# A change to a kernel

A Trainium2 kernel in raw Bass. Each change is traced through the code before it is run; then its result is given, and at the end why.

## The inputs

From the reference program:

~~~python
D_MODEL = 1024
BATCH = 1
SEQ = 256
DEPTH = 2
HG_HEADS = 4
HG_KDIM = 128
HG_VDIM = 128
HG_CHUNK = 64
ATT_GROUPS = ((128, 1), (512, 4), (2048, 16))
N_GROUPS = 3
ATT_HEADS = 4
ATT_DIM = 128
ROPE_THETA = 500000.0
ROPE_DIM = ATT_DIM // 4
D_FF = 4 * D_MODEL
EPS = 1e-6
HG_QK_W = HG_HEADS * HG_KDIM
HG_V_W = HG_HEADS * HG_VDIM
ATT_W = ATT_HEADS * ATT_DIM
ATT_QKV_W = 3 * N_GROUPS * ATT_W
SPLITS = (HG_QK_W, HG_QK_W, HG_V_W, HG_V_W, ATT_QKV_W, D_MODEL, D_MODEL)
N_IN = HG_QK_W + HG_QK_W + HG_V_W + HG_V_W + ATT_QKV_W + D_MODEL + D_MODEL
PLE_DIM = 256
HEAD_DIM = 64
DIFF_HEADS = 4
DIFF_QK = 2 * HEAD_DIM
DIFF_V = 2 * HEAD_DIM
FOX_HEADS = 4
FOX_DIM = HEAD_DIM
RET_HEADS = 4
RET_DIM = HEAD_DIM
WA = DIFF_HEADS * DIFF_V
WB = FOX_HEADS * FOX_DIM
WC = RET_HEADS * RET_DIM
MIX_WIDTH = WA + WB + WC
IN_SIZES = (DIFF_HEADS * DIFF_QK, DIFF_HEADS * DIFF_QK, WA, WB, WB, WB, FOX_HEADS, WC, WC, WC, WC)
IN_COLS = sum(IN_SIZES)
Q_BLOCK = 128
RET_CHUNK = 128
def setup_inputs(seed=0):
    out = dict(first_inputs(seed))
    for name, value in second_inputs(seed + 1).items():
        if name != "x":
            out[name + "_2"] = value
    return out
def setup_inputs(seed=0):
    import zlib
    import numpy as np
    out = dict(_drawn_inputs(seed))
    spreads = {}
    factors = {'ple_norm_2': 3.126, 'norm1_g': 3.14, 'hg_norm_g': 2.84, 'lambda_q2_2': 4.423}
    for name, (base, spread) in spreads.items():
        noise = np.random.default_rng([zlib.crc32(name.encode()), seed]).standard_normal(out[name].shape)
        drawn = base * np.exp(spread * noise) if base else spread * noise
        out[name] = __import__('jax').numpy.asarray(drawn.astype(out[name].dtype))
    for name, factor in factors.items():
        out[name] = (out[name] * factor).astype(out[name].dtype)
    return out
~~~

## The kernel

This version passes the check below. Parts that the changes do not touch are left out, as marked.

~~~python
import numpy as np
import concourse.bass as bass
from concourse import mybir
from contextlib import ExitStack
F32 = mybir.dt.float32
F32R = mybir.dt.float32r
BF16 = mybir.dt.bfloat16
I8 = mybir.dt.int8
U32 = mybir.dt.uint32
ALU = mybir.AluOpType
ACT = mybir.ActivationFunctionType
AX = mybir.AxisListType
P = 128
T = 2
D = 1024
EPS = 1e-6
RAW = 5
WR = 3
LAM_INIT = [0.8 - 0.6 * float(np.exp(-0.3 * i)) for i in range(2)]
FF2, FE, NE = 2816, 3584, 8
A0 = 2048
LEVELS = [0, 1, 2, 4, 8, 16, 32, 64]
class Eng:
    def __init__(self, e, sem):
        self.e, self.sem, self.n, self.seen = e, sem, 0, {}
    def at(self, *toks):
        for tok in toks:
            if tok is None:
                continue
            key, sem, val = tok
            if self.seen.get(key, 0) < val:
                self.seen[key] = val
                self.e.wait_ge(sem, val)
        return self.e
    def i(self, ins):
        ins.then_inc(self.sem, 1)
        self.n += 1
        return (self.sem.name, self.sem, self.n)
    @property
    def last(self):
        return (self.sem.name, self.sem, self.n) if self.n else None
def plan(dr):
    out = []
    def rows(w, kp, c0, n):
        return w[kp * 512:kp * 512 + 512, c0:c0 + n].rearrange("(k p) n -> p k n", p=P)
    def up(key, w, c0, n, K=D):
        for kp in range(K // 512):
            out.append(((key, kp), rows(w, kp, c0, n), 4, n))
    def down(key, w, r0, K):
        for kp in range(K // 256):
            out.append(((key, kp), w[r0 + kp * 256:r0 + kp * 256 + 256, :].rearrange("(k p) n -> p k n", p=P), 2, D))
    def mlp(key, gate, upw, dn, F):
        ng = -(-F // 512)
        for n in range(ng + 1):
            w = min(512, F - n * 512)
            if n < ng:
                if gate is not None:
                    up((key, "g", n), gate, n * 512, w)
                up((key, "u", n), upw, n * 512, w)
            if n:
                down((key, "d", n - 1), dn, (n - 1) * 512, min(512, F - (n - 1) * 512))
# ... lines 62 to 70 left out
    for l in range(2):
# ... lines 72 to 74 left out
        for n in range(2):
            up(("out2", l, n), dr["w_out_2"][l], n * 512, 512)
        if l == 0:
            mlp(("m2", 0), dr["dense_w_gate_2"][0], dr["dense_w_up_2"][0], dr["dense_w_down_2"][0], FF2)
        else:
            for e in range(NE):
                mlp(("moe", e), dr["moe_w_gate_2"][0, e], dr["moe_w_up_2"][0, e], dr["moe_w_down_2"][0, e], FE)
        down(("pp", l), dr["ple_proj_2"][l], 0, 256)
        for n in range(2):
            up(("pg", l, n), dr["ple_gate_2"][l], n * 512, 512)
    return out
def program(nc, dr, cf, cb, ci, out):
    ctx = ExitStack()
    with ctx:
        def sb(name, shape, dt=F32):
            return ctx.enter_context(nc.sbuf_tensor(name, shape, dt))
        def sem(name):
            return ctx.enter_context(nc.semaphore(name))
        PS = ctx.enter_context(nc.psum_tensor("PS", [P, 8, 512], F32))
        raw = sb("raw", [P, RAW, 2048])
        WH = sb("WH", [P, WR, 2048], F32R)
        WL = sb("WL", [P, WR, 2048], F32R)
        XTH = sb("XTH", [P, 8, 256], F32R)
        XTL = sb("XTL", [P, 8, 256], F32R)
        HTH = sb("HTH", [P, 4, 256], F32R)
        HTL = sb("HTL", [P, 4, 256], F32R)
        RTH = sb("RTH", [P, 8, 8], F32R)
        RTL = sb("RTL", [P, 8, 8], F32R)
        X = sb("X", [P, T, D])
        XN = sb("XN", [P, T, D])
        AR = sb("AR", [P, 16384])
        CF = sb("CF", [P, cf.shape[1]])
        CB = sb("CB", [P, cb.shape[1]], BF16)
        CI = sb("CI", [P, ci.shape[1]], I8)
        G = sb("G", [P, 128])
        GR = sb("GR", [P, 128])
        sm = sb("sm", [P, 256])
        RT = sb("RT", [P, 64])
        LQ = sb("LQ", [P, 2, 4, 64])
        BF = sb("BF", [P, 2, 4])
        idx = sb("idx", [P, 2, 8], U32)
        PE = Eng(nc.tensor, sem("s_pe"))
        V = Eng(nc.vector, sem("s_v"))
        S = Eng(nc.scalar, sem("s_s"))
        GP = Eng(nc.gpsimd, sem("s_g"))
        SP = Eng(nc.sync, sem("s_sp"))
        ident = CF[:, 0:128]
        tri = CF[:, 128:256]
        ones = CF[:, 256:384]
        ropeA = CF[:, 384:448].rearrange("p (t d) -> p t d", t=2)
        ropeB = CF[:, 448:512].rearrange("p (t d) -> p t d", t=2)
        rotA = CF[:, 512:640].rearrange("p (t d) -> p t d", t=2)
        rotB = CF[:, 640:768].rearrange("p (t d) -> p t d", t=2)
        iota8 = CF[:, 768:776]
        RD = CF[:, 776:776 + 1024].rearrange("p (h t) -> p h t", h=4)
        mask1 = [CB[:, 0:384].rearrange("p (g k) -> p g k", g=3), CB[:, 384:1152].rearrange("p (g k) -> p g k", g=3)]
        mask2 = [CB[:, 0:128], CB[:, 1152:1408]]
        hmask = [CI[:, i * 128:(i + 1) * 128] for i in range(8)]
        def small(name, pairs):
            s = sem(name)
            for a, b in pairs:
                nc.sync.dma_start(a, b).then_inc(s, 16)
            return (name, s, 16 * len(pairs))
        ld_x = small("ld_x", [(X[:, :, :], dr["x"][0].rearrange("(t p) d -> p t d", p=P))])
        rows, pairs = {}, []
        def grow(key, ap, n):
            k = sum(v[1] for v in rows.values())
            rows[key] = (k, n)
            pairs.append((GR[k:k + n, :], ap.rearrange("(c p) -> c p", p=P)))
# ... lines 144 to 153 left out
        NG = sum(v[1] for v in rows.values())
        ld_c = small("ld_c", [(CF[:, :], cf), (AR[:, 1024:2432], cb), (AR[:, 0:1024], ci)])
        ld_g = small("ld_g", pairs)
        PIECES = plan(dr)
        dsem = [sem(f"ld_w{i}") for i in range(RAW)]
        raw_free = [[] for _ in range(RAW)]
        loaded, split_tok, pe_done = [], [], []
        def load():
            i = len(loaded)
            if i >= len(PIECES):
                return
            _, src, nb, n = PIECES[i]
            s = i % RAW
            SP.at(*raw_free[s])
            nc.sync.dma_start(raw[:, s, 0:nb * n].rearrange("p (k n) -> p k n", k=nb), src).then_inc(dsem[s], 16)
            loaded.append((f"ld_w{s}", dsem[s], 16 * (i // RAW + 1)))
        def split():
# ... lines 171 to 182 left out
        for _ in range(RAW):
            load()
        bg = []
        def tick():
            for g in list(bg):
                try:
                    next(g)
                except StopIteration:
                    bg.remove(g)
        def drain():
            while bg:
                tick()
        def take(key):
            i = len(pe_done)
            assert PIECES[i][0] == key, (PIECES[i][0], key)
            while len(split_tok) < min(i + WR, len(PIECES)):
                split()
            PE.at(split_tok[i])
            _, _, nb, n = PIECES[i]
            w = i % WR
            return [f[:, w, 0:nb * n].rearrange("p (k n) -> p k n", k=nb) for f in (WH, WL)]
        bank_free = [[] for _ in range(8)]
        def mm3(o, lh, ll, rh, rl, start, stop):
            nc.tensor.matmul(o, lh, rh, start=start, stop=False, skip_group_check=True)
            nc.tensor.matmul(o, lh, rl, start=False, stop=False, skip_group_check=True)
            return nc.tensor.matmul(o, ll, rh, start=False, stop=stop, skip_group_check=True)
        def up(key, n, ready, K=D, k0=0, banks=(4, 5), mid=None):
            nk = K // 512
            toks = [None, None]
            PE.at(*ready)
            for kp in range(nk):
                wh, wl = take((key, kp))
                for t in range(T):
                    if kp == 0:
                        PE.at(*bank_free[banks[t]])
                    for k in range(4):
                        kk = k0 + kp * 4 + k
                        last = mm3(PS[:, banks[t], 0:n], XTH[:, kk, t * P:t * P + P], XTL[:, kk, t * P:t * P + P],
                                   wh[:, k, :], wl[:, k, :], kp == 0 and k == 0, kp == nk - 1 and k == 3)
                    if kp == nk - 1 or t == 1:
                        toks[t] = PE.i(last)
                pe_done.append(PE.last)
                if kp < nk - 1:
                    if mid is not None:
                        mid()
                    tick()
            return toks
        def down(key, K, lh, ll, ready, first, final):
            PE.at(*ready)
            if first:
                PE.at(*bank_free[0], *bank_free[1], *bank_free[2], *bank_free[3])
            nk = K // 256
            for kp in range(nk):
                wh, wl = take((key, kp))
                for t in range(T):
                    for j in range(2):
                        for k in range(2):
                            kk = kp * 2 + k
                            last = mm3(PS[:, 2 * t + j, :], lh[:, kk, t * P:t * P + P], ll[:, kk, t * P:t * P + P],
                                       wh[:, k, j * 512:j * 512 + 512], wl[:, k, j * 512:j * 512 + 512],
                                       first and kk == 0, final and kk == 2 * nk - 1)
                pe_done.append(PE.i(last))
                tick()
            return PE.last
# ... lines 247 to 249 left out
        bank_free[7] = [g_all]
        S.at(ld_c)
        V.i(V.at(ld_c).tensor_copy(CB[:, :], AR[:, 1024:2432]))
        ci_tok = V.i(V.at(ld_c).tensor_copy(CI[:, :], AR[:, 0:1024]))
        def gc(key, c=0, n=1):
            return G[:, rows[key][0] + c:rows[key][0] + c + n]
        LB = sm[:, 0:4]
        OMB = sm[:, 4:8]
# ... lines 258 to 268 left out
        def rstd(xready, xn_free):
            a = None
            for t in range(T):
                a = S.i(S.at(*xready, *xn_free, V.last).activation(XN[:, t, :], X[:, t, :], ACT.Square,
                                                                   accum_out=ss[:, t:t + 1]))
            a = V.i(V.at(a).tensor_scalar(rs, ss, 1.0 / D, EPS, ALU.mult, ALU.add))
            a = S.i(S.at(a).activation(rs, rs, ACT.Sqrt))
            return V.i(V.at(a).reciprocal(rs, rs))
        def to_xt(src, ready, gains, c0=0, nch=8, dst=None):
            dh, dl = dst if dst is not None else (XTH, XTL)
            wr = []
# ... lines 280 to 307 left out
            return [wr[-2], wr[-1], tp]
        def norm_t(key, xready, xn_free):
            r = rstd(xready, xn_free)
            for t in range(T):
                a = V.i(V.at(r).tensor_scalar(XN[:, t, :], X[:, t, :], rs[:, t:t + 1], None, ALU.mult))
            return to_xt(XN, [a], [gc(key, c) for c in range(8)])
        def block_norm(gain_dram, name, dst, xready, xn_free):
            gb = AR[:, 0:1024]
            s = sem(name)
            SP.at(*xready, PE.last, V.last, S.last)
            nc.sync.dma_start(gb, gain_dram.partition_broadcast(P)).then_inc(s, 16)
            r = rstd(xready, xn_free)
            for t in range(T):
                a = V.i(V.at(r, (name, s, 16)).scalar_tensor_tensor(
                    out=dst[:, t, :], in0=X[:, t, :], scalar=rs[:, t:t + 1], in1=gb, op0=ALU.mult, op1=ALU.mult))
            return a
        HM = AR[:, 15360:16384].rearrange("p (t n) -> p t n", t=2)
        def mlp(key, gated, F, ready, comb=None, first=True, final=True):
            ng = -(-F // 512)
            hm_tok = ht_tok = None
            tr_last = [None]
            for n in range(ng + 1):
                w = min(512, F - n * 512)
                state = {}
                def turn(n=n):
                    wp = min(512, F - (n - 1) * 512)
                    toks = []
                    pd = PE.last
                    for r in range(wp // 256):
                        b = 6 + r
                        PE.at(*hm_tok, *bank_free[b])
                        for c in range(2):
                            for t in range(T):
                                last = nc.tensor.transpose(PS[:, b, c * 256 + t * P:c * 256 + t * P + P],
                                                           HM[:, t, (2 * r + c) * P:(2 * r + c) * P + P], ident)
                        tp = PE.i(last)
                        pv = PS[:, b, :].rearrange("p (c m) -> p c m", c=2)
                        a = S.i(S.at(tp, pd).copy(HTH[:, 2 * r:2 * r + 2, :], pv))
                        v = V.i(V.at(a, tp, pd).tensor_tensor(HTL[:, 2 * r:2 * r + 2, :], pv,
                                                              HTH[:, 2 * r:2 * r + 2, :].bitcast(F32), ALU.subtract))
                        bank_free[b] = [a, v]
                        toks += [a, v]
                    state["ht"] = toks
                    tr_last[0] = PE.last
# ... lines 352 to 391 left out
            return d
        def add_x(tok):
            r = []
            for t in range(T):
                for j in range(2):
                    v = V.i(V.at(tok).tensor_tensor(X[:, t, j * 512:j * 512 + 512], PS[:, 2 * t + j, :],
                                                    X[:, t, j * 512:j * 512 + 512], ALU.add))
                    bank_free[2 * t + j] = [v]
            return v
        def out_proj(key, ready):
            for n in range(2):
                tk = up((key[0], key[1], n), 512, ready)
                for t in range(T):
                    v = V.i(V.at(tk[t]).tensor_tensor(X[:, t, n * 512:n * 512 + 512], PS[:, 4 + t, :],
                                                      X[:, t, n * 512:n * 512 + 512], ALU.add))
                    bank_free[4 + t] = [v]
                tick()
            return v
        QT = AR[:, 0:3072].rearrange("p (g h m) -> p g h m", g=3, h=4)
        KT = AR[:, 3072:6144].rearrange("p (g h m) -> p g h m", g=3, h=4)
        VV = AR[:, 6144:9216].rearrange("p (t g n) -> p t g n", t=2, g=3)
        GG = AR[:, 9216:10240].rearrange("p (t n) -> p t n", t=2)
        VH = AR[:, 6144:7168].rearrange("p (t n) -> p t n", t=2)
        SG = AR[:, 7168:8192]
        TOT = AR[:, 8192:9216]
        HQ = AR[:, 10240:11264]
        HK = AR[:, 11264:12288]
        ATT = AR[:, 12288:13312].rearrange("p (a m) -> p a m", a=8)
        ATX = AR[:, 13312:13824].rearrange("p (h m) -> p h m", h=4)
        TT = AR[:, 13824:14336]
        ZT = AR[:, 14336:15360].rearrange("p (t n) -> p t n", t=2)
        RP = AR[:, 15360:15872].rearrange("p (t x) -> p t x", t=2)
        ZB = AR[:, 10240:12288].rearrange("p (t n) -> p t n", t=2)
        SC = AR[:, 12288:13824].rearrange("p (b n) -> p b n", b=2)
        PT = AR[:, 13824:15360].rearrange("p (b n) -> p b n", b=2)
        OA = AR[:, 15360:16384].rearrange("p (t n) -> p t n", t=2)
        def turn_heads(src, ready, np_=P, nh=4, wd=P):
            toks = []
            for b in range(nh // 2):
                PE.at(*ready, *bank_free[6 + b])
                for c in range(2):
                    for t in range(T):
                        last = nc.tensor.transpose(PS[0:wd, 6 + b, c * 256 + t * P:c * 256 + t * P + P],
                                                   src(t, 2 * b + c), ident)
                toks.append(PE.i(last))
            return toks
# ... lines 438 to 515 left out
            def sA(i):
                q = tasks[i]
                PE.at(*q["ready"], *bank_free[0], *bank_free[1])
                for o, lh, rh in q["scores"]:
                    last = nc.tensor.matmul(o, lh, rh, start=True, stop=True)
                st[i]["s"] = PE.i(last)
# ... lines 522 to 527 left out
                    v = V.i(nc.vector.scalar_tensor_tensor(out=dst, in0=ps, scalar=q["scale"], in1=mk,
                                                           op0=ALU.mult, op1=ALU.add))
# ... lines 530 to 560 left out
            def sE(i):
                q, b = tasks[i], i % 2
                PE.at(*st[i]["ev"], *bank_free[q["obank"]] if q["ofirst"] else [])
                PE.at(*st[i]["ev"])
                for o, chunks in q["pv"]:
                    for j, (c, v) in enumerate(chunks):
                        last = nc.tensor.matmul(o, PT[:, b, c * P:c * P + P], v, start=(j == 0), stop=(j == len(chunks) - 1))
                st[i]["pv"] = PE.i(last)
                if q["after"] is not None:
                    q["after"](st[i]["pv"], st[i]["e"])
# ... lines 571 to 581 left out
        ar_free = [ci_tok]
        for l in range(2):
# ... lines 584 to 587 left out
            def qk1(which, g, tk):
# ... lines 589 to 598 left out
                for t in range(T):
                    A = ropeA[:, t, :].unsqueeze(1).to_broadcast([P, 4, 32])
                    B = ropeB[:, t, :].unsqueeze(1).to_broadcast([P, 4, 32])
# ... lines 602 to 614 left out
                yield
            def hq(which, tk):
                for t in range(T):
                    a = S.i(S.at(tk[t], ztr[0], *ar_free).copy(ZT[:, t, :], PS[:, 4 + t, :]))
# ... lines 619 to 644 left out
                yield
            def plain(dst, tk, fn, wait=()):
                for t in range(T):
                    if fn is None:
                        a = S.i(S.at(tk[t], *wait).copy(dst(t), PS[:, 4 + t, :]))
                    else:
                        a = S.i(S.at(tk[t], *wait).activation(dst(t), PS[:, 4 + t, :], fn))
                    bank_free[4 + t] = [a]
                return a
            for g in range(17):
# ... lines 655 to 675 left out
                if g == 12:
# ... lines 677 to 680 left out
                    for t in range(T):
                        nk = (t + 1) * P
                        for h in range(4):
# ... lines 684 to 691 left out
                            def mask(s2, t=t, nk=nk):
                                if t == 0:
                                    return [(s2, PS[:, 0, 0:384], CB[:, 0:384])]
                                return [(s2[:, 0:512], PS[:, 0, :], CB[:, 384:896]),
                                        (s2[:, 512:768], PS[:, 1, 0:256], CB[:, 896:1152])]
                            chunks = [(gg * (t + 1) + kc, VV[:, kc, gg, h * P:h * P + P])
                                      for gg in range(3) for kc in range(t + 1)]
                            def after(pv, e, t=t, h=h):
                                if h < 3:
                                    return
                                rden = sm[:, 72 + 4 * t:76 + 4 * t]
                                v = V.i(V.at(e, V.last).reciprocal(rden, sm[:, 64 + 4 * t:68 + 4 * t]))
                                v = V.i(V.at(v, pv, *st["done"]).tensor_tensor(
                                    OA[:, t, :].rearrange("p (h m) -> p h m", h=4),
                                    PS[:, 2 + t, :].rearrange("p (h m) -> p h m", h=4),
                                    rden.unsqueeze(2).to_broadcast([P, 4, P]), ALU.mult))
                                bank_free[2 + t] = [v]
                                st["oa"] = v
# ... lines 710 to 744 left out
        v = block_norm(dr["final_norm_g"], "ld_f1", X, xr, xn_free)
        xr = [v]
        s_m = sem("ld_m")
        nld = 0
        for l in range(2):
            for j, nm in enumerate(("lambda_q1_2", "lambda_k1_2", "lambda_q2_2", "lambda_k2_2")):
                nc.sync.dma_start(LQ[:, l, j, :], dr[nm][l].partition_broadcast(P)).then_inc(s_m, 16)
                nld += 16
            nc.sync.dma_start(BF[:, l, :], dr["b_forget_2"][l].partition_broadcast(P)).then_inc(s_m, 16)
            nld += 16
        nc.sync.dma_start(RT[:, :].rearrange("p (c e) -> p c e", c=8),
                          dr["router_2"][0].rearrange("(c p) e -> p c e", p=P)).then_inc(s_m, 16)
        ld_m = ("ld_m", s_m, nld + 16)
        NLAM = sm[:, 80:82]
# ... lines 759 to 770 left out
        rt_tok = V.i(V.at(ra).tensor_tensor(RTL[:, :, :], RT[:, :].rearrange("p (c e) -> p c e", c=8),
                                            RTH[:, :, :].bitcast(F32), ALU.subtract))
        ar_free = [v, S.last, PE.last]
        def a2(o, n, **k):
            return AR[:, o:o + n]
        QAT = a2(0, 1024).rearrange("p (c m) -> p c m", c=4)
        KAT = a2(1024, 1024).rearrange("p (c m) -> p c m", c=4)
        VA = a2(2048, 1024).rearrange("p (t n) -> p t n", t=2)
        QB = a2(3072, 528).rearrange("p (t h d) -> p t h d", t=2, h=4)
        KB = a2(3600, 528).rearrange("p (t h d) -> p t h d", t=2, h=4)
        QBT = a2(4128, 1024).rearrange("p (h m) -> p h m", h=4)
        KBT = a2(5152, 1024).rearrange("p (h m) -> p h m", h=4)
        VB = a2(6176, 512).rearrange("p (t n) -> p t n", t=2)
        QKC = a2(6688, 1024).rearrange("p (c m) -> p c m", c=4)
        VC = a2(7712, 512).rearrange("p (t n) -> p t n", t=2)
        GC = a2(8224, 512).rearrange("p (t n) -> p t n", t=2)
        RA = a2(8736, 1536).rearrange("p (h n) -> p h n", h=4)
        SQ = a2(10272, 512)
        LF = sm[:, 88:136]
        MIX = XN
        for l in range(2):
# ... lines 792 to 795 left out
            def qk_a(dst, tk, name, rot=False):
# ... lines 797 to 800 left out
                if rot:
                    for t in range(T):
# ... lines 803 to 805 left out
                        A = rotA[:, t, :].unsqueeze(1).to_broadcast([P, 8, 64])
                        B = rotB[:, t, :].unsqueeze(1).to_broadcast([P, 8, 64])
# ... lines 808 to 886 left out
                        def mask(s2, nk=nk, t=t):
                            if kind == "diff":
                                return [(s2[:, j * nk:j * nk + nk], PS[:, j, 0:nk], mask2[t]) for j in range(2)]
                            m = mask2[t].unsqueeze(1).to_broadcast([P, 2, nk])
                            return [(s2.rearrange("p (a k) -> p a k", a=2),
                                     PS[:, 0, 0:2 * nk].rearrange("p (a k) -> p a k", a=2), m)]
# ... lines 893 to 964 left out
            def chain(*gens):
                for g in gens:
                    yield from g()
# ... lines 968 to 988 left out
            def seq():
                yield from soft2("diff", [ztr[0], V.last, S.last])
                yield from soft2("fox", [PE.last, V.last, S.last])
                yield from diff_norm()
# ... lines 993 to 1007 left out
            if l == 0:
                d = mlp(("m2", 0), True, FF2, xt)
            else:
                combs = []
                for t in range(T):
                    PE.at(rt_tok, *xt, *bank_free[7])
                    for k in range(8):
                        last = mm3(PS[:, 7, 8 * t:8 * t + 8], XTH[:, k, t * P:t * P + P], XTL[:, k, t * P:t * P + P],
                                   RTH[:, k, :], RTL[:, k, :], k == 0, k == 7)
                    tk = PE.i(last)
                    lg, mx, gt = sm[:, 152:160], sm[:, 160:168], sm[:, 168:176]
                    f8, oh = sm[:, 176:184], sm[:, 184:192]
                    cm = sm[:, 192 + 8 * t:200 + 8 * t]
                    v = V.i(V.at(tk, V.last).tensor_copy(lg, PS[:, 7, 8 * t:8 * t + 8]))
                    bank_free[7] = [v]
                    v = V.i(V.at(v).max(mx, lg))
                    v = V.i(V.at(v).max_index(idx[:, t, :], mx, lg))
                    v = V.i(V.at(v).tensor_copy(f8, idx[:, t, :]))
                    v = V.i(V.at(v).tensor_tensor(gt[:, 0:1], mx[:, 1:2], mx[:, 0:1], ALU.subtract))
                    a = S.i(S.at(v).activation(gt[:, 1:2], gt[:, 0:1], ACT.Exp))
                    v = V.i(V.at(a).tensor_scalar(gt[:, 2:3], gt[:, 1:2], 1.0, None, ALU.add))
                    v = V.i(V.at(v).reciprocal(gt[:, 2:3], gt[:, 2:3]))
                    v = V.i(V.at(v).tensor_tensor(gt[:, 3:4], gt[:, 1:2], gt[:, 2:3], ALU.mult))
                    v = V.i(V.at(v).tensor_scalar(cm, iota8, f8[:, 0:1], gt[:, 2:3], ALU.is_equal, ALU.mult))
                    v = V.i(V.at(v).tensor_scalar(oh, iota8, f8[:, 1:2], gt[:, 3:4], ALU.is_equal, ALU.mult))
                    v = V.i(V.at(v).tensor_tensor(cm, cm, oh, ALU.add))
                    combs.append(cm)
                V.at(v)
                for e in range(NE):
                    d = mlp(("moe", e), True, FE, xt, comb=[c[:, e:e + 1] for c in combs],
                            first=e == 0, final=e == NE - 1)
            v = add_x(d)
            xt = norm_t(("pn", l), [v], [xt[2]])
            PP = AR[:, 0:512].rearrange("p (t n) -> p t n", t=2)
            SGT = AR[:, 2048:4096].rearrange("p (t n) -> p t n", t=2)
            s_p = sem(f"ld_p{l}")
            SP.at(PE.last, V.last, S.last)
            nc.sync.dma_start(PP, dr["p_2"][l, 0].rearrange("(t p) n -> p t n", p=P)).then_inc(s_p, 16)
            pt = to_xt(PP, [(f"ld_p{l}", s_p, 16)], [None] * 2, 0, 2, dst=(HTH, HTL))
            d = down(("pp", l), 256, HTH, HTL, pt, True, True)
# ... lines 1048 to 1061 left out
        SP.at(v)
        nc.sync.dma_start(out[0].rearrange("(t p) d -> p t d", p=P), XN[:, :, :]).then_inc(s_o, 16)
        nc.sync.wait_ge(s_o, 16)
def constants():
    i = np.arange(128)
    cf = np.zeros((128, 776 + 1024), np.float32)
    cf[:, 0:128] = np.eye(128)
    cf[:, 128:256] = i[:, None] <= i[None, :]
    cf[:, 256:384] = 1.0
    pos = np.arange(256, dtype=np.float32)
    f1 = (np.float32(500000.0) ** (-np.arange(0, 32, 2, dtype=np.float32) / np.float32(32))).astype(np.float32)
    a1 = (pos[:, None] * f1[None, :]).astype(np.float32).astype(np.float64)
    f2 = (np.float32(10000.0) ** (-np.arange(32, dtype=np.float32) / np.float32(32))).astype(np.float32)
    a2 = (pos[:, None] * f2[None, :]).astype(np.float32).astype(np.float64)
    for o, w, ang in ((384, 32, a1), (512, 64, a2)):
        A = np.concatenate([np.cos(ang), np.cos(ang)], 1).astype(np.float32).reshape(2, 128, w)
        B = np.concatenate([-np.sin(ang), np.sin(ang)], 1).astype(np.float32).reshape(2, 128, w)
        cf[:, o:o + 2 * w] = A.transpose(1, 0, 2).reshape(128, 2 * w)
        cf[:, o + 2 * w:o + 4 * w] = B.transpose(1, 0, 2).reshape(128, 2 * w)
    cf[:, 768:776] = np.arange(8)
    lg = np.log1p(-np.exp2(-5.0 - np.arange(4)))
    d = np.arange(256)[None, :] - i[:, None]
    for h in range(4):
        cf[:, 776 + 256 * h:776 + 256 * h + 256] = np.where(d >= 0, np.exp(np.maximum(d, 0) * lg[h]), 0.0) * 0.125
    neg = -1e30
    cb = np.zeros((128, 1408), np.float32)
    for t in range(2):
        q = t * 128 + i[:, None]
        k = np.arange((t + 1) * 128)[None, :]
        for g, (w, dil) in enumerate(((128, 1), (512, 4), (2048, 16))):
            ok = (k <= q) & (q - k <= w) & ((q - k) % dil == 0)
            o = g * 128 if t == 0 else 384 + g * 256
            cb[:, o:o + (t + 1) * 128] = np.where(ok, 0.0, neg)
    cb[:, 1152:1408] = np.where(np.arange(256)[None, :] <= 128 + i[:, None], 0.0, neg)
    ci = np.zeros((128, 1024), np.float32)
    s, t = i[:, None], i[None, :]
    for li, m in enumerate(LEVELS):
        if m == 0:
            ok = s == t
        else:
            ok = (s // (2 * m) == t // (2 * m)) & ((s // m) % 2 == 0) & ((t // m) % 2 == 1)
        ci[:, li * 128:li * 128 + 128] = ok
    return cf, cb, ci
_INS = ["x", "norm1_g", "w_in", "hg_lower_bounds", "hg_norm_g", "w_branch_a", "w_branch_b", "w_out", "norm2_g", "w_up",
# ... lines 1106 to 1109 left out
def kernel(**inputs):
# ... lines 1111 to 1113 left out
    arrays, dr = {}, {}
    for name in _INS:
        a = np.ascontiguousarray(inputs[name])
        arrays[f"in_{name}"] = a
        dr[name] = nc.dram_tensor(f"in_{name}", a.shape, mybir.dt.from_np(a.dtype), kind="ExternalInput").ap()
    cs = []
    for name, a in zip(("cf", "cb", "ci"), constants()):
        arrays[f"const_{name}"] = a
        cs.append(nc.dram_tensor(f"const_{name}", a.shape, mybir.dt.from_np(a.dtype), kind="ExternalInput").ap())
    o = nc.dram_tensor("out_0", (1, 256, 1024), F32, kind="ExternalOutput").ap()
# ... lines 1124 to 1127 left out
~~~

## The check

Each version is built for the chip and then run in the instruction-level simulator with its race detector on. The run must end, and the outputs must be finite and agree with the reference within bounds. A version can fail by a data race, a semaphore race, a deadlock, NaN or inf, wrong values, a read of memory that it has not written, or a refusal by the build. The simulator fills memory that was never written with NaN and refuses most reads of bytes that still belong to an earlier tile.

## Change 1, to the kernel above

~~~diff
--- before.py
+++ after.py
@@ -77,8 +77,15 @@
         if l == 0:
             mlp(("m2", 0), dr["dense_w_gate_2"][0], dr["dense_w_up_2"][0], dr["dense_w_down_2"][0], FF2)
         else:
-            for e in range(NE):
-                mlp(("moe", e), dr["moe_w_gate_2"][0, e], dr["moe_w_up_2"][0, e], dr["moe_w_down_2"][0, e], FE)
+            gr = [(e, n) for e in range(NE) for n in range(FE // 512)]
+            for i in range(len(gr) + 1):
+                if i < len(gr):
+                    e, n = gr[i]
+                    up(("moe", "g", e, n), dr["moe_w_gate_2"][0, e], n * 512, 512)
+                    up(("moe", "u", e, n), dr["moe_w_up_2"][0, e], n * 512, 512)
+                if i:
+                    e, n = gr[i - 1]
+                    down(("moe", "d", e, n), dr["moe_w_down_2"][0, e], n * 512, 512)
         down(("pp", l), dr["ple_proj_2"][l], 0, 256)
         for n in range(2):
             up(("pg", l, n), dr["ple_gate_2"][l], n * 512, 512)
@@ -110,8 +117,10 @@
         GR = sb("GR", [P, 128])
         sm = sb("sm", [P, 256])
         RT = sb("RT", [P, 64])
-        LQ = sb("LQ", [P, 2, 4, 64])
+        LQ = AR[:, 8192:8704].rearrange("p (l j d) -> p l j d", l=2, j=4)
         BF = sb("BF", [P, 2, 4])
+        sm2 = sb("sm2", [P, 64])
+        CNT = sb("CNT", [P, 1], mybir.dt.int32)
         idx = sb("idx", [P, 2, 8], U32)
         PE = Eng(nc.tensor, sem("s_pe"))
         V = Eng(nc.vector, sem("s_v"))
@@ -125,7 +134,7 @@
         ropeB = CF[:, 448:512].rearrange("p (t d) -> p t d", t=2)
         rotA = CF[:, 512:640].rearrange("p (t d) -> p t d", t=2)
         rotB = CF[:, 640:768].rearrange("p (t d) -> p t d", t=2)
-        iota8 = CF[:, 768:776]
+        iota = CF[:, 1800:1928]
         RD = CF[:, 776:776 + 1024].rearrange("p (h t) -> p h t", h=4)
         mask1 = [CB[:, 0:384].rearrange("p (g k) -> p g k", g=3), CB[:, 384:1152].rearrange("p (g k) -> p g k", g=3)]
         mask2 = [CB[:, 0:128], CB[:, 1152:1408]]
@@ -407,6 +416,275 @@
                     bank_free[4 + t] = [v]
                 tick()
             return v
+        SEL = sm2[:, 0:16]
+        SLOT = sm2[:, 16:32]
+        SLOT2 = sm2[:, 32:48]
+        COMB = sm2[:, 48:64]
+        def moe(xt):
+            for t in range(T):
+                PE.at(rt_tok, *xt, *bank_free[7])
+                for k in range(8):
+                    last = mm3(PS[:, 7, 8 * t:8 * t + 8], XTH[:, k, t * P:t * P + P], XTL[:, k, t * P:t * P + P],
+                               RTH[:, k, :], RTL[:, k, :], k == 0, k == 7)
+                tk = PE.i(last)
+                lg, mx, gt = sm[:, 152:160], sm[:, 160:168], sm[:, 168:176]
+                f8, oh = sm[:, 176:184], sm[:, 184:192]
+                cm, sel = COMB[:, 8 * t:8 * t + 8], SEL[:, 8 * t:8 * t + 8]
+                v = V.i(V.at(tk, V.last).tensor_copy(lg, PS[:, 7, 8 * t:8 * t + 8]))
+                bank_free[7] = [v]
+                v = V.i(V.at(v).max(mx, lg))
+                v = V.i(V.at(v).max_index(idx[:, t, :], mx, lg))
+                v = V.i(V.at(v).tensor_copy(f8, idx[:, t, :]))
+                v = V.i(V.at(v).tensor_tensor(gt[:, 0:1], mx[:, 1:2], mx[:, 0:1], ALU.subtract))
+                a = S.i(S.at(v).activation(gt[:, 1:2], gt[:, 0:1], ACT.Exp))
+                v = V.i(V.at(a).tensor_scalar(gt[:, 2:3], gt[:, 1:2], 1.0, None, ALU.add))
+                v = V.i(V.at(v).reciprocal(gt[:, 2:3], gt[:, 2:3]))
+                v = V.i(V.at(v).tensor_tensor(gt[:, 3:4], gt[:, 1:2], gt[:, 2:3], ALU.mult))
+                V.i(V.at(v).tensor_scalar(sel, iota[:, 0:8], f8[:, 0:1], None, ALU.is_equal))
+                v = V.i(V.at(v).tensor_scalar(oh, iota[:, 0:8], f8[:, 1:2], None, ALU.is_equal))
+                V.i(V.at(v).tensor_scalar(cm, sel, gt[:, 2:3], None, ALU.mult))
+                v = V.i(V.at(v).tensor_tensor(sel, sel, oh, ALU.add))
+                v = V.i(V.at(v).scalar_tensor_tensor(out=cm, in0=oh, scalar=gt[:, 3:4], in1=cm, op0=ALU.mult, op1=ALU.add))
+            PE.at(v)
+            nc.tensor.matmul(PS[:, 7, 0:8], tri, SEL[:, 0:8], start=True, stop=True)
+            nc.tensor.matmul(PS[:, 7, 8:16], ones, SEL[:, 0:8], start=True, stop=False)
+            nc.tensor.matmul(PS[:, 7, 8:16], tri, SEL[:, 8:16], start=False, stop=True)
+            nc.tensor.matmul(PS[:, 7, 16:24], ones, SEL[:, 0:8], start=True, stop=False)
+            tk = PE.i(nc.tensor.matmul(PS[:, 7, 16:24], ones, SEL[:, 8:16], start=False, stop=True))
+            v = V.i(V.at(tk).tensor_tensor(SLOT, PS[:, 7, 0:16], SEL, ALU.mult))
+            v = V.i(V.at(v).tensor_scalar(SLOT, SLOT, -1.0, None, ALU.add))
+            V.i(V.at(v).tensor_scalar(SLOT2, SLOT, -128.0, None, ALU.add))
+            v = V.i(V.at(v).tensor_reduce(sm[:, 184:185], PS[:, 7, 16:24], AX.X, ALU.max))
+            bank_free[7] = [v]
+            cnt_tok = slot_tok = V.i(V.at(v).tensor_copy(CNT[:, :], sm[:, 184:185]))
+            nfg = [gc(("nf", 1), c) for c in range(8)]
+            GPM = AR[:, 0:512].rearrange("p (b t j) -> p b t j", b=2, t=2)
+            PCM = AR[:, 512:1024].rearrange("p (b t j) -> p b t j", b=2, t=2)
+            PTM = AR[:, 1024:1536].rearrange("p (b m) -> p b m", b=2)
+            YE = AR[:, 1536:2560]
+            HX = AR[:, 15360:16384].rearrange("p (b n) -> p b n", b=2)
+            xg, ptm, up_last, sc_last = {}, {}, {}, {}
+            def select(g, pc, slot, e, wait):
+                for t in range(T):
+                    k = 8 * t + e
+                    V.i(V.at(*wait).tensor_scalar(g[:, t, :], iota, slot[:, k:k + 1], None, ALU.is_equal))
+                    v = V.i(nc.vector.tensor_scalar(pc[:, t, :], iota, slot[:, k:k + 1], COMB[:, k:k + 1],
+                                                    ALU.is_equal, ALU.mult))
+                return v
+            def prep(e):
+                b = e % 2
+                sl = slice(b * P, b * P + P)
+                v = select(GPM[:, b], PCM[:, b], SLOT, e, [slot_tok, *ar_free, up_last.get(e - 2)])
+                yield
+                wr = []
+                for half, bank in enumerate((7, 3)):
+                    PE.at(v, *bank_free[bank])
+                    for c in range(4):
+                        cc = 4 * half + c
+                        for t in range(T):
+                            last = nc.tensor.matmul(PS[:, bank, c * P:c * P + P], XN[:, t, cc * P:cc * P + P],
+                                                    GPM[:, b, t, :], start=t == 0, stop=t == 1)
+                    tk = PE.i(last)
+                    for c in range(4):
+                        cc = 4 * half + c
+                        a = S.i(S.at(tk, up_last.get(e - 2)).activation(XTH[:, cc, sl], PS[:, bank, c * P:c * P + P], ACT.Copy,
+                                                     scale=nfg[cc]))
+                    for c in range(4):
+                        cc = 4 * half + c
+                        w = V.i(V.at(a, tk, up_last.get(e - 2)).scalar_tensor_tensor(
+                            out=XTL[:, cc, sl], in0=PS[:, bank, c * P:c * P + P], scalar=nfg[cc],
+                            in1=XTH[:, cc, sl].bitcast(F32), op0=ALU.mult, op1=ALU.subtract))
+                    bank_free[bank] = [w]
+                    wr += [a, w]
+                xg[e] = wr
+                yield
+                PE.at(v, *bank_free[7])
+                for t in range(T):
+                    last = nc.tensor.transpose(PS[:, 7, t * P:t * P + P], PCM[:, b, t, :], ident)
+                tk = PE.i(last)
+                w = V.i(V.at(tk, sc_last.get(e - 2)).tensor_copy(PTM[:, b, :], PS[:, 7, 0:256]))
+                bank_free[7] = [w]
+                ptm[e] = w
+                yield
+            def up1(key, e, bank, mid=None):
+                sl = slice((e % 2) * P, (e % 2) * P + P)
+                PE.at(*xg[e])
+                for kp in range(2):
+                    wh, wl = take((key, kp))
+                    if kp == 0:
+                        PE.at(*bank_free[bank])
+                    for k in range(4):
+                        last = mm3(PS[:, bank, :], XTH[:, 4 * kp + k, sl], XTL[:, 4 * kp + k, sl], wh[:, k, :], wl[:, k, :],
+                                   kp + k == 0, kp == 1 and k == 3)
+                    pe_done.append(PE.i(last))
+                    if kp == 0 and mid is not None:
+                        mid()
+                    tick()
+                return PE.last
+            def put_back(e, d):
+                a = S.i(S.at(d, sc_last.get(e - 1)).copy(YE[:, 0:512], PS[:, 0, :]))
+                v = V.i(V.at(d, sc_last.get(e - 1)).tensor_copy(YE[:, 512:1024], PS[:, 1, :]))
+                bank_free[0], bank_free[1] = [a], [v]
+                yield
+                for t in range(T):
+                    for j in range(2):
+                        PE.at(a, v, ptm[e], *bank_free[2 + j])
+                        tk = PE.i(nc.tensor.matmul(PS[:, 2 + j, :], PTM[:, e % 2, t * P:t * P + P],
+                                                   YE[:, j * 512:j * 512 + 512], start=True, stop=True))
+                        xo = X[:, t, j * 512:j * 512 + 512]
+                        w = V.i(V.at(tk).tensor_tensor(xo, PS[:, 2 + j, :], xo, ALU.add))
+                        bank_free[2 + j] = [w]
+                sc_last[e] = tk
+                yield
+            for _ in prep(0):
+                pass
+            gr = [(e, n) for e in range(NE) for n in range(FE // 512)]
+            hm = {}
+            ht = {}
+            def turn(i):
+                pd = PE.last
+                PE.at(hm[i], *bank_free[6])
+                for c in range(4):
+                    last = nc.tensor.transpose(PS[:, 6, c * P:c * P + P], HX[:, i % 2, c * P:c * P + P], ident)
+                tp = PE.i(last)
+                pv = PS[:, 6, :].rearrange("p (c m) -> p c m", c=4)
+                a = S.i(S.at(tp, pd).copy(HTH[:, :, 0:P], pv))
+                w = V.i(V.at(a, tp, pd).tensor_tensor(HTL[:, :, 0:P], pv, HTH[:, :, 0:P].bitcast(F32), ALU.subtract))
+                bank_free[6] = [a, w]
+                ht[i] = [a, w, tp]
+            for i in range(len(gr) + 1):
+                if i < len(gr):
+                    e, n = gr[i]
+                    if n == 0 and e not in xg:
+                        drain()
+                    tg = up1(("moe", "g", e, n), e, 4, mid=(lambda i=i: turn(i - 1)) if i else None)
+                    hx = HX[:, i % 2, :]
+                    old = ht[i - 2][2] if i >= 2 else None
+                    a = S.i(S.at(tg, old, *ar_free).activation(hx, PS[:, 4, :], ACT.Silu))
+                    bank_free[4] = [a]
+                    tu = up1(("moe", "u", e, n), e, 5)
+                    w = V.i(V.at(tu, a).tensor_tensor(hx, PS[:, 5, :], hx, ALU.mult))
+                    bank_free[5] = [w]
+                    hm[i] = w
+                    if n == FE // 512 - 1:
+                        up_last[e] = PE.last
+                    if n == 2 and e + 1 < NE:
+                        bg.append(prep(e + 1))
+                else:
+                    turn(i - 1)
+                if i:
+                    e, n = gr[i - 1]
+                    PE.at(*ht[i - 1])
+                    if n == 0:
+                        PE.at(*bank_free[0], *bank_free[1])
+                    for kp in range(2):
+                        wh, wl = take((("moe", "d", e, n), kp))
+                        for j in range(2):
+                            for k in range(2):
+                                kk = kp * 2 + k
+                                js = slice(j * 512, j * 512 + 512)
+                                last = mm3(PS[:, j, :], HTH[:, kk, 0:P], HTL[:, kk, 0:P], wh[:, k, js], wl[:, k, js],
+                                           n == 0 and kk == 0, n == FE // 512 - 1 and kk == 3)
+                        pe_done.append(PE.i(last))
+                        tick()
+                    if n == FE // 512 - 1:
+                        bg.append(put_back(e, PE.last))
+            drain()
+            engs = (PE, V, S, SP)
+            for E in (PE, S, SP):
+                E.at(cnt_tok)
+            V.at(cnt_tok)
+            over = nc.values_load(CNT[0:1, 0:1], engines=[mybir.EngineType.PE, mybir.EngineType.DVE,
+                                                          mybir.EngineType.Activation, mybir.EngineType.SP],
+                                  min_val=0, max_val=256)
+            before = [(E, E.n, dict(E.seen)) for E in engs]
+            WB = AR[:, 8192:12288].rearrange("p (b n) -> p b n", b=2)
+            XG2 = AR[:, 12288:13312].rearrange("p (c j) -> p c j", c=8)
+            H2 = AR[:, 13312:13824]
+            HT2 = AR[:, 14336:14848].rearrange("p (c j) -> p c j", c=4)
+            G2 = AR[:, 7168:7424].rearrange("p (t j) -> p t j", t=2)
+            PC2 = AR[:, 7424:7680].rearrange("p (t j) -> p t j", t=2)
+            PT2 = AR[:, 7680:7936]
+            osem = [sem("ld_o0"), sem("ld_o1")]
+            with nc.If(over > 128):
+                nload = [0]
+                buf_free = [PE.last, PE.last]
+                def fetch(src, kb, n):
+                    i = nload[0]
+                    nload[0] += 1
+                    b = i % 2
+                    SP.at(buf_free[b], V.last if i < 2 else None)
+                    nc.sync.dma_start(WB[:, b, 0:kb * n].rearrange("p (k n) -> p k n", k=kb),
+                                      src.rearrange("(k p) n -> p k n", p=P)).then_inc(osem[b], 16)
+                    PE.at((f"ld_o{b}", osem[b], 16 * (i // 2 + 1)))
+                    return WB[:, b, 0:kb * n].rearrange("p (k n) -> p k n", k=kb), b
+                for e in range(NE):
+                    v = select(G2, PC2, SLOT2, e, [slot_tok, PE.last])
+                    for half in range(2):
+                        PE.at(v, V.last)
+                        for c in range(4):
+                            cc = 4 * half + c
+                            for t in range(T):
+                                last = nc.tensor.matmul(PS[:, half, c * P:c * P + P], XN[:, t, cc * P:cc * P + P],
+                                                        G2[:, t, :], start=t == 0, stop=t == 1)
+                        tk = PE.i(last)
+                        for c in range(4):
+                            cc = 4 * half + c
+                            w = V.i(V.at(tk).tensor_scalar(XG2[:, cc, :], PS[:, half, c * P:c * P + P], nfg[cc], None,
+                                                           ALU.mult))
+                    PE.at(w)
+                    for t in range(T):
+                        last = nc.tensor.transpose(PS[:, 2, t * P:t * P + P], PC2[:, t, :], ident)
+                    tk = PE.i(last)
+                    v = V.i(V.at(tk).tensor_copy(PT2, PS[:, 2, 0:256]))
+                    for n in range(FE // 512):
+                        cs = slice(n * 512, n * 512 + 512)
+                        for which, w_ in enumerate((dr["moe_w_gate_2"], dr["moe_w_up_2"])):
+                            PE.at(V.last, S.last)
+                            for kp in range(2):
+                                wb, b = fetch(w_[0, e, kp * 512:kp * 512 + 512, cs], 4, 512)
+                                for k in range(4):
+                                    last = nc.tensor.matmul(PS[:, 4 + which, :], XG2[:, 4 * kp + k, :], wb[:, k, :],
+                                                            start=kp + k == 0, stop=kp == 1 and k == 3)
+                                buf_free[b] = PE.i(last)
+                        tk = PE.last
+                        a = S.i(S.at(tk).activation(H2, PS[:, 4, :], ACT.Silu))
+                        v = V.i(V.at(tk, a).tensor_tensor(H2, PS[:, 5, :], H2, ALU.mult))
+                        PE.at(v)
+                        for c in range(4):
+                            last = nc.tensor.transpose(PS[:, 6, c * P:c * P + P], H2[:, c * P:c * P + P], ident)
+                        tk = PE.i(last)
+                        v = V.i(V.at(tk).tensor_copy(HT2, PS[:, 6, :].rearrange("p (c j) -> p c j", c=4)))
+                        PE.at(v)
+                        for kp in range(2):
+                            wb, b = fetch(dr["moe_w_down_2"][0, e, n * 512 + kp * 256:n * 512 + kp * 256 + 256, :], 2, D)
+                            for j in range(2):
+                                for k in range(2):
+                                    last = nc.tensor.matmul(PS[:, j, :], HT2[:, 2 * kp + k, :], wb[:, k, j * 512:j * 512 + 512],
+                                                            start=n == 0 and kp + k == 0,
+                                                            stop=n == FE // 512 - 1 and kp + k == 2,
+                                                            skip_group_check=True)
+                            buf_free[b] = PE.i(last)
+                    for j in range(2):
+                        v = V.i(V.at(PE.last).tensor_copy(YE[:, j * 512:j * 512 + 512], PS[:, j, :]))
+                    for t in range(T):
+                        for j in range(2):
+                            PE.at(V.last)
+                            tk = PE.i(nc.tensor.matmul(PS[:, 2 + j, :], PT2[:, t * P:t * P + P], YE[:, j * 512:j * 512 + 512],
+                                                       start=True, stop=True))
+                            xo = X[:, t, j * 512:j * 512 + 512]
+                            V.i(V.at(tk).tensor_tensor(xo, PS[:, 2 + j, :], xo, ALU.add))
+            with nc.Else():
+                for E, n0, _ in before:
+                    if E.n > n0:
+                        E.e.wait_ge(E.sem, n0)
+                        E.e.sem_inc(E.sem, E.n - n0)
+            nc.end_ifs()
+            for E, _, seen in before:
+                E.seen = seen
+            for b in range(8):
+                bank_free[b] = [V.last, PE.last, S.last]
+            return V.last
         QT = AR[:, 0:3072].rearrange("p (g h m) -> p g h m", g=3, h=4)
         KT = AR[:, 3072:6144].rearrange("p (g h m) -> p g h m", g=3, h=4)
         VV = AR[:, 6144:9216].rearrange("p (t g n) -> p t g n", t=2, g=3)
@@ -745,6 +1023,7 @@
         v = block_norm(dr["final_norm_g"], "ld_f1", X, xr, xn_free)
         xr = [v]
         s_m = sem("ld_m")
+        SP.at(PE.last, V.last, S.last)
         nld = 0
         for l in range(2):
             for j, nm in enumerate(("lambda_q1_2", "lambda_k1_2", "lambda_q2_2", "lambda_k2_2")):
@@ -1008,36 +1287,10 @@
             if l == 0:
                 d = mlp(("m2", 0), True, FF2, xt)
             else:
-                combs = []
-                for t in range(T):
-                    PE.at(rt_tok, *xt, *bank_free[7])
-                    for k in range(8):
-                        last = mm3(PS[:, 7, 8 * t:8 * t + 8], XTH[:, k, t * P:t * P + P], XTL[:, k, t * P:t * P + P],
-                                   RTH[:, k, :], RTL[:, k, :], k == 0, k == 7)
-                    tk = PE.i(last)
-                    lg, mx, gt = sm[:, 152:160], sm[:, 160:168], sm[:, 168:176]
-                    f8, oh = sm[:, 176:184], sm[:, 184:192]
-                    cm = sm[:, 192 + 8 * t:200 + 8 * t]
-                    v = V.i(V.at(tk, V.last).tensor_copy(lg, PS[:, 7, 8 * t:8 * t + 8]))
-                    bank_free[7] = [v]
-                    v = V.i(V.at(v).max(mx, lg))
-                    v = V.i(V.at(v).max_index(idx[:, t, :], mx, lg))
-                    v = V.i(V.at(v).tensor_copy(f8, idx[:, t, :]))
-                    v = V.i(V.at(v).tensor_tensor(gt[:, 0:1], mx[:, 1:2], mx[:, 0:1], ALU.subtract))
-                    a = S.i(S.at(v).activation(gt[:, 1:2], gt[:, 0:1], ACT.Exp))
-                    v = V.i(V.at(a).tensor_scalar(gt[:, 2:3], gt[:, 1:2], 1.0, None, ALU.add))
-                    v = V.i(V.at(v).reciprocal(gt[:, 2:3], gt[:, 2:3]))
-                    v = V.i(V.at(v).tensor_tensor(gt[:, 3:4], gt[:, 1:2], gt[:, 2:3], ALU.mult))
-                    v = V.i(V.at(v).tensor_scalar(cm, iota8, f8[:, 0:1], gt[:, 2:3], ALU.is_equal, ALU.mult))
-                    v = V.i(V.at(v).tensor_scalar(oh, iota8, f8[:, 1:2], gt[:, 3:4], ALU.is_equal, ALU.mult))
-                    v = V.i(V.at(v).tensor_tensor(cm, cm, oh, ALU.add))
-                    combs.append(cm)
-                V.at(v)
-                for e in range(NE):
-                    d = mlp(("moe", e), True, FE, xt, comb=[c[:, e:e + 1] for c in combs],
-                            first=e == 0, final=e == NE - 1)
-            v = add_x(d)
-            xt = norm_t(("pn", l), [v], [xt[2]])
+                v = moe(xt)
+            if l == 0:
+                v = add_x(d)
+            xt = norm_t(("pn", l), [v], [xt[2], PE.last])
             PP = AR[:, 0:512].rearrange("p (t n) -> p t n", t=2)
             SGT = AR[:, 2048:4096].rearrange("p (t n) -> p t n", t=2)
             s_p = sem(f"ld_p{l}")
@@ -1064,7 +1317,7 @@
         nc.sync.wait_ge(s_o, 16)
 def constants():
     i = np.arange(128)
-    cf = np.zeros((128, 776 + 1024), np.float32)
+    cf = np.zeros((128, 1928), np.float32)
     cf[:, 0:128] = np.eye(128)
     cf[:, 128:256] = i[:, None] <= i[None, :]
     cf[:, 256:384] = 1.0
@@ -1078,7 +1331,7 @@
         B = np.concatenate([-np.sin(ang), np.sin(ang)], 1).astype(np.float32).reshape(2, 128, w)
         cf[:, o:o + 2 * w] = A.transpose(1, 0, 2).reshape(128, 2 * w)
         cf[:, o + 2 * w:o + 4 * w] = B.transpose(1, 0, 2).reshape(128, 2 * w)
-    cf[:, 768:776] = np.arange(8)
+    cf[:, 1800:1928] = np.arange(128)
     lg = np.log1p(-np.exp2(-5.0 - np.arange(4)))
     d = np.arange(256)[None, :] - i[:, None]
     for h in range(4):
~~~

### Trace

1. Hunks in order.
   - `plan` flattens the layer-1 expert pieces into 56 (e, n) pairs: keys `("moe","g"/"u"/"d",e,n)`.
   - LQ moves into AR 8192:8704. `sm2` (256 B) and `CNT` (4 B) are added.
   - `iota` is CF 1800:1928; `iota8` goes.
   - `moe` is new: a router, a slot count in bank 7, gather (`prep`, banks 7 and 3), gate/up (banks 4 and 5), `turn` (6), down (0 and 1), `put_back` (2 and 3), then an If/Else for experts above 128 rows.
   - An SP wait is added before the `ld_m` loads.
   - The call site uses `moe(xt)`, skips `add_x` for l=1 and adds PE.last to xn_free.
   - CF widens to 1928 columns.

2. Space in bytes per partition. raw 40960, WH and WL 49152, XTH/XTL 16384, HTH/HTL 8192, RTH/RTL 512, X/XN 16384, AR 65536, CF 7712, CB 2816, CI 1024, G/GR 1024, sm 1024, RT 256, sm2 256, BF 32, idx 64, CNT 4. The sum is 211332. The Trainium skill (SBUF) gives about 208 KiB usable, 212992. Before the change the sum was 212608, so this version is smaller.

3. Does the piece order match `take`? Trip i=0: g(0,0) kp 0 and 1, u(0,0), no down. i=1: g(0,1), u(0,1), then d(0,0). i=7: g(1,0), u(1,0), d(0,6). i=56: d(7,6) only. The plan emits the same sequence, and FE/512 = 7 exactly. A 512-row `down` is two 256-row pieces, as `for kp in range(2)` takes. Every take is followed by one `pe_done.append`, so slot reuse at `i % WR` keeps its count. The body of `split` is left out.

4. LQ in AR. `SP.at(PE.last, V.last, S.last)` precedes the loads, so earlier users of 8192:8704 on those engines are finished. The loads those tokens depend on were issued earlier on the SP queue, so no cycle arises. `block_norm` writes only AR 0:1024. GC (8224:8736) overlaps LQ, but its first write needs a projection whose normalised input passes through V, after V's earlier work. The lines that read LQ are left out; NLAM in `sm[:, 80:82]` holds two columns, one per layer.

5. Router and slots. `cm` and `sel` are [P,8] halves of sm2. Is `sel` ready when `cm` reads it? That op waits on the token of `oh`, issued after `sel` on V's FIFO. `sel + oh` waits the same, and the final scalar_tensor_tensor waits on a token later than `cm`. PE waits v. `tri` is k<=m, so columns 0:8 are an inclusive count; 8:16 adds ones·SEL0 to tri·SEL1. Each start=True in bank 7 clears bits only, per the Trainium skill (PSUM), and each group closes before the next starts, so the finished columns survive. SLOT = count·SEL − 1 gives −1 where unselected; SLOT2 gives −129, neither matched by iota 0..127. `sm[:, 184:185]` overwrites `oh` after its last reader, through tk.

6. The first gather. Who wrote iota? `cf[:, 1800:1928] = np.arange(128)`; RD ends at 1800. GPM, PCM, PTM and YE occupy AR 0:2560, over QAT, KAT and VA. `select` waits slot_tok, which follows PE, V and the S Exp of the router, so attention work on those engines is over. XN is un-gained, and `scale=nfg[cc]` applies the gain. The definition of row `("nf",1)` is left out. XTH is overwritten after tk, behind the router matmuls on PE, which complete in program order. S reads bank 7 first, V waits `a`, and only then bank_free is set: no two engines share the bank.

7. Middle experts. `prep(e+1)` is queued at n=2 of e, and stages run on later ticks. It rewrites half (e+1)%2 of XTH, last read by expert e−1, closed by `up_last.get(e - 2)` with e shifted. PCM of that parity was transposed an expert earlier. PTM waits sc_last of two experts back; that value exists, since put_back(e−1) is queued at the end of trip (e,0) and runs in trip (e,1), before n=2.

8. put_back against down. d(e,6) ends in the trip of (e+1,0). The next trip's g piece ticks twice: the first tick copies banks 0 and 1 and resets their bank_free, the second scatters. d(e+1,0) comes after those ticks and waits `*bank_free[0], *bank_free[1]`. Does YE get overwritten early? Its writers wait sc_last(e−1). X is added in place on V; PE waits bank_free[2+j] before each scatter, so each add's tk follows the preceding add for that bank, and the prior expert's adds are complete.

9. HX and HTH. HX[i%2] waits the transposes of i−2, `ht[i - 2][2]`, set in trip i−1. `turn(i-1)` runs between kp 0 and 1 of g(i): it waits hm[i−1], and its S copy waits pd, which covers down(i−2). Bank 6 is separate from open bank 4. At i=56 the else calls turn(55). Closed.

10. If/Else. Four engines wait cnt_tok, and CNT is written as int32 by V. `E.at` inside the If alters `seen`; it is restored from `before` afterwards, so no skipped wait survives. In the Else, PE, V and S each wait their own count n0 and add the difference: V 33·8 = 264, PE 56·8 = 448, S 7·8 = 56. Could an increment release a wait before old work is done? `wait_ge(E.sem, n0)` precedes each. SP raises no Eng count. osem is never waited on after the block. SP's earlier weight loads were issued before it.

11. The If body. G2 waits PE.last. The gather waits V.last; earlier S reads of bank 0 were waited by the scatter. XG2 is rewritten after a tk past its readers. WB alternates by buf_free, and each load fills its own semaphore in multiples of 16, with the next load on that buffer after the consumer, as the Trainium skill (DMA) asks. Gate and up wait both V.last and S.last. Down starts at kp+k=0 and stops at 2. Y is added to X once more for slots 128 and up, so coverage reaches 256.

12. Exit. `norm_t(..., [xt[2], PE.last])` keeps XN from being overwritten under the gathers. v is V.last, met in either branch only after the main adds. All bank_free are reset. PP loads wait the three engines.

13. Values. Unused slots gather zeros, give silu(0)·0 = 0, and have zero weights in PTM: finite. Weights match the removed softmax of two, and each selected pair is added once.

14. Weighing: no fault found. The riskiest access is the code after the conditional relying on tokens counted inside it; the Else's wait and sem_inc close it. What remains is unseen builder behaviour of `values_load` and `nc.If`, and the hidden LQ readers. The forecast is a pass.

Verdict before the run: it passes the check (chance of passing: 77 in 100).

### Result

The version passed the check.

## Why change 1 passed

A near version was refused by the build:

~~~text
AssertionError: ran out of SBUF while allocating tensor LQ (dt.float32[128, 2, 4, 64]); need 2048B, have 1856B (base=227488, top=229344)
  line 1376, in kernel: program(nc, dr, cs[0], cs[1], cs[2], o)
  line 120, in program: LQ = sb("LQ", [P, 2, 4, 64])
  line 97, in sb: return ctx.enter_context(nc.sbuf_tensor(name, shape, dt))
~~~

From that version to this one:

~~~diff
--- before.py
+++ after.py
@@ -118,5 +118,5 @@
         sm = sb("sm", [P, 256])
         RT = sb("RT", [P, 64])
-        LQ = sb("LQ", [P, 2, 4, 64])
+        LQ = AR[:, 8192:8704].rearrange("p (l j d) -> p l j d", l=2, j=4)
         BF = sb("BF", [P, 2, 4])
         sm2 = sb("sm2", [P, 64])
@@ -569,5 +569,5 @@
                     if n == FE // 512 - 1:
                         up_last[e] = PE.last
-                    if n == 0 and e + 1 < NE:
+                    if n == 2 and e + 1 < NE:
                         bg.append(prep(e + 1))
                 else:
@@ -1024,4 +1024,5 @@
         xr = [v]
         s_m = sem("ld_m")
+        SP.at(PE.last, V.last, S.last)
         nld = 0
         for l in range(2):
~~~

The place most likely to break was space, and then the bytes reused to win it. In the near version the tensors up to RT sum to 210976 bytes per partition. The message puts LQ's base at 227488, so 16512 bytes lie below them. CF had grown by 128 columns, 512 bytes. LQ needs 2 x 4 x 64 x 4 = 2048 bytes and 1856 remain, so the builder refuses `LQ = sb("LQ", [P, 2, 4, 64])`.

The line `LQ = AR[:, 8192:8704].rearrange(...)` removes that allocation. BF, sm2, CNT and idx then need 32 + 256 + 4 + 64 = 356 bytes. Before the change CF was 512 bytes smaller, and LQ fitted.

The hunk from `n == 0` to `n == 2` has no part in this refusal, which is raised at line 120, before the expert loop is reached. By the code it matters later: with `n == 0`, from expert 1 on, `prep(e + 1)` would look up its `sc_last` value one tick before the scatter in `put_back` of expert e-1, and so would not wait for that scatter. No run shows this.

The rule is the builder's, from the message. The Trainium skill (SBUF) gives about 208 KiB, which agrees roughly; the message's figures leave 212832 bytes for these tensors.

The move makes LQ share bytes with earlier AR contents. `SP.at(PE.last, V.last, S.last)` before the loads orders them after all work issued so far on those three engines. No run of a version with the move but without that wait is shown. The lines that read LQ are left out; their ordering before `VC` (7712:8224) and `GC` (8224:8736), which both overlap LQ, are written rests on the pass.

On a chip. No chip run of this version is shown, and a pass in the simulator leaves that open.

The trace in hindsight. The forecast was right. Step 2 decided the space question: its 211332 bytes for this version and 212608 for the old one both recount, and the near version's message shows how little room there was. Step 4 found the wait that guards the reused AR bytes. The counts in step 10 recount as well: 33, 56 and 7 increments per expert give 264, 448 and 56. No step's conclusion proves false here, but two are inexact. Step 4 names only `GC` as overlapping LQ, while `VC` also does, at 8192:8224. Step 5 calls `cm` and `sel` halves of sm2; they are halves of its 16-column slices COMB and SEL, which changes nothing in its argument. Step 7's ordering of `put_back` before `prep` holds because of the `n == 2` in the second hunk.

Step 4 rested on left-out lines for LQ's readers, step 3 for `split` and step 6 for the row `("nf",1)`. The pass settles these for the simulator, with the acceptance of `values_load` and `nc.If`. It does not show that the branch for more than 128 rows ran.

To carry over. When a change widens one SBUF tensor in a nearly full kernel, add the bytes up to each later allocation; when a tensor is moved into a shared arena to fit, check that its load waits for the arena's earlier users and that its readers finish before the next writer.
